# A change to a kernel

A Trainium2 kernel in raw Bass. Each change is traced through the code before it is run; then its result is given, and at the end why.

## The inputs

From the reference program:

~~~python
D_MODEL = 1024
BATCH = 1
SEQ = 256
DEPTH = 1
DEC_BATCH = 8
DEC_SEQ = 4
PAST_LEN = 1024
PAGE_SIZE = 128
CONV_CH = D_MODEL // 2
CONV_K = 3
N_HEADS = 8
N_KV_HEADS = 2
GROUP = N_HEADS // N_KV_HEADS
HEAD_DIM = 64
CMP_STRIDE = 16
CMP_LEN = 2 * CMP_STRIDE
CMP_HIDDEN = 2 * HEAD_DIM
SEL_BLOCK = 64
SEL_TOPN = 16
WINDOW = 512
BAND_BLOCK = 128
Q_BLOCK = 128
ROPE_THETA = 10000.0
PEER_HEADS = 8
PEER_NKEYS = 128
PEER_EXPERTS = PEER_NKEYS * PEER_NKEYS
PEER_QDIM = 256
PEER_HALF = PEER_QDIM // 2
PEER_TOPK = 16
PEER_BLOCK = 128
RMS_EPS = 1e-6
NEG = -1e30
FORCE_BONUS = 1e4
Q_W = N_HEADS * HEAD_DIM
KV_W = N_KV_HEADS * HEAD_DIM
IN_SIZES = (CONV_CH, CONV_CH, CONV_CH, Q_W, KV_W, KV_W, KV_W, KV_W, KV_W, KV_W, 3 * N_HEADS, 2 * D_MODEL)
IN_WIDTH = sum(IN_SIZES)
kernel_name = 'hybrid_shortconv_nsa_peer_step'
~~~

The reference program's inputs, by name, type and shape:

~~~text
x_prompt: float32 [1, 256, 1024]
x_sample: float32 [8, 4, 1024]
cache_cmp_k: float32 [1, 80, 128, 2, 64]
cache_cmp_v: float32 [1, 80, 128, 2, 64]
cache_slc_k: float32 [1, 80, 128, 2, 64]
cache_slc_v: float32 [1, 80, 128, 2, 64]
cache_win_k: float32 [1, 8, 512, 2, 64]
cache_win_v: float32 [1, 8, 512, 2, 64]
state_conv: float32 [1, 8, 2, 512]
page_table: int32 [8, 8]
norm_mix: float32 [1, 1024]
w_in: float32 [1, 1024, 4888]
conv_w: float32 [1, 3, 512]
cmp_pos_k: float32 [1, 32, 64]
cmp_w1_k: float32 [1, 32, 64, 128]
cmp_b1_k: float32 [1, 128]
cmp_w2_k: float32 [1, 128, 64]
cmp_pos_v: float32 [1, 32, 64]
cmp_w1_v: float32 [1, 32, 64, 128]
cmp_b1_v: float32 [1, 128]
cmp_w2_v: float32 [1, 128, 64]
q_norm: float32 [1, 64]
k_norm_cmp: float32 [1, 64]
k_norm_slc: float32 [1, 64]
k_norm_win: float32 [1, 64]
w_out_conv: float32 [1, 512, 1024]
w_out_nsa: float32 [1, 512, 1024]
w_o: float32 [1, 1024, 1024]
norm_ffn: float32 [1, 1024]
peer_wq: float32 [1, 1024, 2048]
peer_sub_keys: float32 [1, 8, 2, 128, 128]
peer_u: float32 [1, 16384, 1024]
peer_v: float32 [1, 16384, 1024]
~~~

## The kernel

This version passes the check below. Parts that the changes do not touch are left out, as marked.

~~~python
from contextlib import ExitStack
import numpy as np
import concourse.bass as bass
from concourse import mybir
D = 1024
SEQ = 256
NB = 8
NQ = 4
PAST = 1024
PAGE = 128
NPOOL = 80
NH, NG, R = 8, 2, 4
HD = 64
# ... lines 14 to 20 left out
P = 128
NS = NB * NQ
NT = SEQ + NS
# ... lines 24 to 27 left out
PAGES = PAST // PAGE
SETB = 4
# ... lines 30 to 45 left out
W_TOK, W_CONV, W_MG, W_YC, W_YN, W_O, W_Q, W_U, W_V, W_END = 0, 12, 24, 40, 44, 48, 56, 72, 200, 328
# ... lines 47 to 52 left out
CONST, NCONST = columns([("iota", P), ("ident", P), ("ones", P), ("cos", 3 * HD), ("sin", 3 * HD), ("causal", 2 * P),
                         ("cmpmask", 32), ("newmask", 2 * NS), ("winmask", NQ), ("ov", NSEL), ("forced", NSEL),
                         ("jp1", NSEL), ("rep", 2 * P), ("gsel", NH), ("iota16", PTOP)])
SMALL, NSMALL = columns([("norm_mix", KC), ("norm_ffn", KC), ("conv_w", 12), ("b1", 2), ("pos", 32),
                         ("state", 4 * NB * 2), ("gain", 12 * HD), ("kcgain", HD), ("w2", 2 * HD)])
ARENA = PK * NT
# ... lines 59 to 65 stand in the diff
                    ("tv", 3 * 128), ("ti", 128), ("ab", 256), ("abf", 256), ("gi", 9 * P), ("z8", 48), ("rr", 2 * NT)])
RT["cand"], RT["eq"] = (0, 2048), (2048, 4096)
assert USED <= HALF * NT, USED
# ... lines 69 to 76 stand in the diff
    return min(max(w_group(j) + 1, 0), GROUPS) * GRP
Q_TILES, U_TILES = 16, PK
POOL_LOW = (Q_TILES + 2, Q_TILES + ROUTE_AT + 2)
# ... lines 80 to 88 left out
def program(nc, A, O):
    with ExitStack() as ctx:
        def sb(name, shape, dt=F32):
            return ctx.enter_context(nc.sbuf_tensor(name, shape, dt))
        def sem(name):
            return ctx.enter_context(nc.semaphore(name))
        ps = ctx.enter_context(nc.psum_tensor("ps", [P, 8, 512], F32))
        with nc.sbuf_tensor("aux", [P, AUX], F32) as aux:
            pass
# ... lines 98 to 102 left out
        h2_hi = sb("h2_hi", [P, KC, NT], F32R)
        mov_hi.append(h2_hi[:, 0:2, :].rearrange("p k n -> p (k n)"))
        mov_lo.append(h2_hi[:, 2:4, :].rearrange("p k n -> p (k n)"))
# ... lines 106 to 111 stand in the diff
        ptab = sb("ptab", [1, 64], I32)
        oh = aux[:, HOT:HOT + 2 * GRP * 2 * P].rearrange("p (i x o c) -> p i x o c", i=2, x=GRP, o=2)
        with nc.sbuf_tensor("arena", [P, ARENA], F32) as arena:
            pass
# ... lines 116 to 122 left out
        bias = aux[:, STATS + 102 + 9 * NH:STATS + 104 + 9 * NH]
# ... lines 124 to 126 left out
        def M(name):
            a, b = SMALL[name]
            return sml[:, a:b]
        def ar(name, lo=0, n=None):
            a, b = AR[name]
            return arena[:, a + lo:(b if n is None else a + lo + n)]
# ... lines 133 to 140 left out
        ident = C("ident")
        rr = ar("rr").rearrange("p (i n) -> p i n", i=2)
        rr2 = rt("rr").rearrange("p (i n) -> p i n", i=2)
        hg = arena[:, 0:KC * NT].rearrange("p (k n) -> p k n", k=KC)
        rows = arena[:, :].rearrange("p (j n) -> p j n", n=NT)
        ptok = ar("b", 0, 3 * QKV).rearrange("p (t c) -> p t c", t=3)
        qn = ar("b", 3 * QKV, 768)
        qr = ar("b", 3 * QKV + 768, 768)
        tmpq = ar("b", 3 * QKV + 1536, 768)
        xsq = ar("b", 0, KC * NT).rearrange("p (k n) -> p k n", k=KC)
        xsq2 = ar("vset", 0, KC * NT).rearrange("p (k n) -> p k n", k=KC)
# ... lines 152 to 161 stand in the diff
        qbn = ar("qbn").rearrange("p (b m) -> p b m", b=NB)
        qbr = ar("qbr").rearrange("p (b m) -> p b m", b=NB)
        ksT, kwT = ar("ksT"), ar("kwT")
        zT = ar("z").rearrange("p (k n) -> p k n", k=4)
        oT = ar("oT").rearrange("p (r n) -> p r n", r=R)
        up = ar("up").rearrange("p (k n) -> p k n", k=4)
        us = ar("us").rearrange("p (k b n) -> p k b n", k=4, b=NB)
        vnew = ar("vnew").rearrange("p (t c) -> p t c", t=3)
        kcT = ar("kcT")
        vc = ar("vc").rearrange("p (b c) -> p b c", c=P)
        sec, hid = ar("sec"), ar("hid")
        kcn = ar("kcn").rearrange("p (t c) -> p t c", c=P)
# ... lines 174 to 177 left out
        S = Sems()
        def low_done(eng, e):
            eng.wait_ge(S["w_low_pool" if on_pool(e) else "w_low"], low_count(e))
        ring_in = [sem(f"ring_in{i}") for i in range(RING)]
        def link_on(eng, s):
            count = [0]
            def link(ins):
                count[0] += 1
                ins.then_inc(s, 1)
# ... lines 187 to 201 stand in the diff
            elif b == 2:
                eng.wait_ge(S["kcn_turned"], 5)
                eng.wait_ge(S["comp_out"], 10)
            elif b:
                eng.wait_ge(S["p_scored"], 4)
            if h == 2:
                eng.dma_start(kplaces[b % 4][2], A["cache_win_kT"][b]).then_inc(S[f"k_in{b % 4}_2"], 16)
                return
            for p in range(4):
                at = b * PAGES + 4 * h + p
                page = eng.value_load(ptab[0:1, at:at + 1], min_val=0, max_val=NPOOL - 1)
                eng.dma_start(kplaces[b % 4][h][:, p * P:(p + 1) * P], A["cache_slc_k"][bass.ds(page, 1)].rearrange("o p c -> (o p) c"))\
# ... lines 214 to 217 left out
        def slot_ready(eng, i):
            eng.wait_ge(ring_in[i % RING], 16 * (i // RING + 1))
        @block.sync
        def _(sp):
            for i in range(4):
                sp.dma_start(xT[:, 2 * i:2 * i + 2, :], A["xT"][:, 2 * i:2 * i + 2, :]).then_inc(S[f"x_in{i}"], 16)
            def load(i):
# ... lines 225 to 228 left out
                if i < W_CONV:
                    w = PIECES[i // 4][1]
                    sp.dma_start(ring[:, i % RING, 0:2 * w], A[f"wtok{i // 4}"][i % 4]).then_inc(ring_in[i % RING], 16)
                    return
                src = A["wT"][i - W_CONV] if i < W_YC else A["wout"][i - W_YC]
                sp.dma_start(ring[:, i % RING, :], src).then_inc(ring_in[i % RING], 16)
            for i in range(W_CONV):
                load(i)
                if i == RING - 1:
                    sp.dma_start(ar("a", 0, 4096), A["w1"]).then_inc(S["w1_in"], 16)
# ... lines 239 to 243 left out
            for i in range(W_CONV, W_U):
# ... lines 245 to 256 left out
                if i == W_YN - 1:
                    sp.dma_start(xT[:, :, :], A["xT"]).then_inc(S["x_again"], 16)
# ... lines 259 to 261 left out
                if i == W_Q - 1:
                    sp.dma_start(rt("sub"), A["sub"]).then_inc(S["sub_in"], 16)
            for j in range(PK):
                low_done(sp, W_U + j - RING - W_Q)
                sp.dma_start(ring[:, j % RING, :], A["uT"][j]).then_inc(ring_in[j % RING], 16)
            for t in range(PK):
                low_done(sp, W_V + t - RING - W_Q)
                sp.dma_start(ring[:, t % RING, :], A["v"][v_tile(t)]).then_inc(ring_in[t % RING], 16)
# ... lines 270 to 277 left out
        def _(pool):
            pool.memset(ar("qbn"), 0.0).then_inc(S["zeroed"], 1)
            pool.memset(ar("qbr"), 0.0).then_inc(S["zeroed"], 1)
            pool.memset(up[:, :, 0:2], 0.0).then_inc(S["zeroed"], 1)
            pool.memset(hid[:, :], 0.0).then_inc(S["zeroed"], 1)
            pool.dma_start(ptab[:, :], A["pages"]).then_inc(S["ptab_in"], 16)
            pool.wait_ge(S["ptab_in"], 16)
            def load_values(s):
                for b4 in range(SETB):
                    b = SETB * s + b4
                    for p in range(PAGES):
                        page = pool.value_load(ptab[0:1, b * PAGES + p:b * PAGES + p + 1], min_val=0, max_val=NPOOL - 1)
                        pool.dma_start(vset[s][:, (b4 * 8 + p) * P:(b4 * 8 + p + 1) * P],
                                       A["cache_slc_v"][bass.ds(page, 1)].rearrange("o p c -> (o p) c")).then_inc(S[f"v_in{s}"], 16)
                    pool.dma_start(vset[s][:, 4096 + b4 * 512:4096 + (b4 + 1) * 512].rearrange("p (t c) -> p t c", t=4),
                                   A["cache_win_v"][b].rearrange("(t p) c -> p t c", p=P)).then_inc(S[f"v_in{s}"], 16)
# ... lines 294 to 301 left out
            pool.wait_ge(S["comp_mm"], 10)
# ... lines 303 to 312 left out
        def _(act):
            act.dma_start(cst[:, :], A["consts"]).then_inc(S["consts_in"], 16)
            act.dma_start(sml[:, :], A["smalls"]).then_inc(S["smalls_in"], 16)
# ... lines 316 to 319 left out
            act.activation(rr[:, 1, :], rr[:, 0, :], ACT.Sqrt).then_inc(S["x_std"], 1)
            act.wait_ge(S["ptab_in"], 16)
            load_chunks(act, 2)
            for p, (c0, w) in enumerate(PIECES):
                act.wait_ge(S["slots_used"], 4 * (p + 1))
                for t, (n0, n) in enumerate(TILES):
                    act.activation(ptok[0:n, t, c0:c0 + w], ps[0:n, 3 * (p % 2) + t, 0:w], ACT.Copy).then_inc(S["tok_copied"], 1)
            def copy_cc(c):
# ... lines 328 to 330 left out
                act.activation(rr[:, 1, :], ps[:, 5, 0:NT], ACT.Copy).then_inc(S["cc_copied"], 1)
            for t, (n0, n) in enumerate(TILES):
# ... lines 333 to 335 left out
                for name, c in (("kc", C_KC), ("vc", C_VC)):
                    act.dma_start(O[name][n0:n0 + n, :], ptok[0:n, t, c:c + P]).then_inc(S["kv_rows_out"], 16)
                act.dma_start(O["vs"][n0:n0 + n, :], ptok[0:n, t, C_VS:C_VS + P]).then_inc(S["rows_out"], 16)
                copy_cc(t)
                act.wait_ge(S["qk_ready"], t + 1)
                act.dma_start(O["ks"][n0:n0 + n, :], qr[0:n, 512:640]).then_inc(S["k_rows_out"], 16)
                for v, src in enumerate([qr[0:n, 640:768], ptok[0:n, t, C_VS + P:C_VS + 2 * P]]):
                    done = S[["k_rows_out", "rows_out"][v]]
                    if t < 2:
                        act.dma_start(O[["kw", "vw"][v]][n0:n0 + n, :], src).then_inc(done, 16)
                    else:
                        act.dma_start(O[["wk", "wv"][v]][:, WINDOW - NQ:WINDOW, :], src).then_inc(done, 16)
                act.wait_ge(S["qk_turned"], t + 1)
                if t < 2:
                    act.activation(qnT[:, :, n0:n0 + n], ps[:, 0, :].rearrange("p (r n) -> p r n", r=R), ACT.Copy)
                    act.activation(qrT[:, :, n0:n0 + n], ps[:, 1, :].rearrange("p (r n) -> p r n", r=R), ACT.Copy)
# ... lines 352 to 358 stand in the diff
                    act.wait_ge(S["zeroed"], 4)
                    for i, q in enumerate((qbn, qbr)):
                        for g in range(NG):
                            for r in range(R):
                                act.activation(
                                    q[64 * g:64 * g + 64, :, 16 * g:16 * g + 16].rearrange("p b (q r) -> p b q r", r=R)[:, :, :, r],
                                    ps[64 * g:64 * g + 64, i, r * P:r * P + NS].rearrange("p (b q) -> p b q", b=NB), ACT.Copy)
                act.activation(ksT[:, n0:n0 + n], ps[:, 2, 0:n], ACT.Copy)
                act.activation(kwT[:, n0:n0 + n], ps[:, 2, P:P + n], ACT.Copy).then_inc(S["qT_copied"], 1)
# ... lines 368 to 370 left out
            act.wait_ge(S["u_ready"], 4)
            cstate = O["cstate"].rearrange("p (k n) -> p k n", k=4)
# ... lines 373 to 381 stand in the diff
                    act.wait_ge(S["kcn_var"], 1)
# ... lines 383 to 393 stand in the diff
                act.wait_ge(S["comp_out"], u + 1)
                if v == 0:
                    act.activation(kcn[0:n, t, :], ps[0:n, 5, 0:P], ACT.Copy).then_inc(S["cmp_copied"], 1)
                elif t < 4:
                    act.activation(vc[0:64, 2 * t:2 * t + 2, :], ps[0:64, 5, 0:256].rearrange("p (b c) -> p b c", b=2), ACT.Copy)\
                        .then_inc(S["cmp_copied"], 1)
                else:
                    act.activation(vc[0:16, 8, :], ps[0:16, 5, 0:P], ACT.Copy).then_inc(S["cmp_copied"], 1)
                if u == 7:
                    for t in range(5):
# ... lines 404 to 409 stand in the diff
                for c in range(4):
                    i = 4 * u + c
                    act.wait_ge(S["slots_used"], W_MG + i + 1)
                    act.activation(mg[:, i, :], ps[:, 6 + i % 2, 0:NT], ACT.Exp, scale=-1.0).then_inc(S["mg_exp"], 1)
                    if c == 0:
# ... lines 415 to 417 left out
                        for i8 in range(8):
                            last = act.activation(sc[:, i8 * nk:(i8 + 1) * nk], sc[:, i8 * nk:(i8 + 1) * nk], ACT.Exp,
                                                  bias=st[:, i8:i8 + 1], accum_out=st[:, 16 + i8:17 + i8])
# ... lines 421 to 423 left out
                act.activation(pT[:, 0:w // 2], ps[:, 0:2, :].rearrange("p b c -> p (b c)")[:, 0:w // 2], ACT.Copy)
                act.activation(pT[0:16, 2048:2560], ps[0:16, 4, :], ACT.Copy).then_inc(S["pT_act"], 1)
                act.wait_ge(S["po_mm"], u + 1)
                act.activation(oT[64 * g:64 * g + 64, :, qt * P:(qt + 1) * P],
                               ps[64 * g:64 * g + 64, 5, :].rearrange("p (r n) -> p r n", r=R), ACT.Copy).then_inc(S["po_copied"], 1)
            def sample_exps(s):
                act.wait_ge(S["sc_max"], s + 1)
                act.activation(sc[:, 1600:1663], sc[:, 1600:1663], ACT.Exp, bias=st[:, 2:3], accum_out=st[:, 10:11]).then_inc(S["sc_exp"], 1)
                act.wait_ge(S["ss_max"], s + 1)
                act.activation(sc[:, 0:1056], sc[:, 0:1056], ACT.Exp, bias=st[:, 0:1], accum_out=st[:, 8:9])
                act.activation(sc[:, 1056:1600], sc[:, 1056:1600], ACT.Exp, bias=st[:, 1:2], accum_out=st[:, 9:10]).then_inc(S["ss_exp"], 1)
# ... lines 435 to 453 stand in the diff
                if e >= 2:
                    act.wait_ge(S["hi_used"], e - 1)
                    low_done(act, e - 2)
                act.activation(w_hi[e % 2][:, :], ring[:, (W_Q + e) % RING, :], ACT.Copy).then_inc(S["w_high"], 1)
            for k in range(KC):
# ... lines 459 to 461 left out
                act.activation(hg_hi[:, k, :], hg[:, k, :], ACT.Copy).then_inc(S["hg_high"], 1)
# ... lines 463 to 468 left out
            for i in range(Q_TILES):
                w_high(i + 2)
                if i < KC:
                    act.wait_ge(S["h2_ready"], i + 1)
                    act.activation(h2_hi[:, i, :], hg[:, i, :], ACT.Copy).then_inc(S["h2_high"], 1)
            for t, (n0, n) in enumerate(TILES):
# ... lines 475 to 477 left out
                act.activation(rt("sp")[:, t * 2048:t * 2048 + w], ps[:, b0:b0 + 4, :].rearrange("p b c -> p (b c)")[:, 0:w], ACT.Copy)\
# ... lines 479 to 498 left out
            def mov_high(pp):
# ... lines 500 to 502 left out
                act.activation(mov_hi[pp % 2][:, :], arena[:, 2 * pp * NT:(2 * pp + 2) * NT], ACT.Copy).then_inc(S["mov_high"], 1)
# ... lines 504 to 527 left out
        def _(dve):
            link = link_on(dve, S["dve_order"])
            def mean_square(rr):
                dve.tensor_scalar(rr[:, 0, :], ps[:, 0, 0:NT], 1.0 / D, EPS, ALU.mult, ALU.add).then_inc(S["x_var"], 1)
            def scaled(out, k, gain, rr):
                return dve.scalar_tensor_tensor(out=out[:, k, :], in0=xT[:, k, :], scalar=gain[:, k:k + 1], in1=rr[:, 0, :],
# ... lines 534 to 537 left out
            mean_square(rr)
            dve.wait_ge(S["x_std"], 1)
            link(dve.reciprocal(rr[:, 0, :], rr[:, 1, :]))
# ... lines 541 to 546 stand in the diff
                dve.wait_ge(S["tok_copied"], 3 + t + 1)
                if t:
                    dve.wait_ge(S["qk_turned"], t)
                    dve.wait_ge(S["k_rows_out"], 32 * t)
                qk = ptok[0:n, t, 0:768]
                link(dve.tensor_tensor(tmpq[0:n, :], qk, qk, ALU.mult))
                link(dve.tensor_reduce(st[0:n, 0:12], heads(tmpq[0:n, :]), AX.X, ALU.add))
                dve.tensor_scalar(st[0:n, 0:12], st[0:n, 0:12], 1.0 / HD, EPS, ALU.mult, ALU.add).then_inc(S["qk_var"], 1)
# ... lines 555 to 557 left out
                link(dve.tensor_tensor(qn[0:n, :], qn[0:n, :], M("gain")[0:n, :], ALU.mult))
# ... lines 559 to 563 left out
                dve.tensor_tensor(qr[0:n, :], qr[0:n, :], tmpq[0:n, :], ALU.add).then_inc(S["qk_ready"], 1)
            cw = M("conv_w").rearrange("p (k c) -> p k c", k=3)
            def conv(c):
                dve.wait_ge(S["cc_copied"], c + 1)
                dve.wait_ge(S["slots_used"], W_CONV + 3 * c + 2)
                dve.tensor_tensor(up[:, c, 2:258], ps[:, 6, 0:SEQ], rr[:, 1, 0:SEQ], ALU.mult)
                dve.tensor_tensor(us[:, c, :, 2:6], ps[:, 6, SEQ:NT].rearrange("p (b n) -> p b n", b=NB),
                                  rr[:, 1, SEQ:NT].rearrange("p (b n) -> p b n", b=NB), ALU.mult).then_inc(S["u_ready"], 1)
                dve.wait_ge(S["u_ready"], c + 1)
                z_p, z_s = zT[:, c, 0:SEQ], zT[:, c, SEQ:NT].rearrange("p (b n) -> p b n", b=NB)
                dve.tensor_scalar(z_p, up[:, c, 0:SEQ], cw[:, 0, c:c + 1], None, ALU.mult)
                link(dve.tensor_scalar(z_s, us[:, c, :, 0:4], cw[:, 0, c:c + 1], None, ALU.mult))
                for k in (1, 2):
                    dve.scalar_tensor_tensor(out=z_p, in0=up[:, c, k:k + SEQ], scalar=cw[:, k, c:c + 1], in1=z_p, op0=ALU.mult, op1=ALU.add)
                    link(dve.scalar_tensor_tensor(out=z_s, in0=us[:, c, :, k:k + 4], scalar=cw[:, k, c:c + 1], in1=z_s, op0=ALU.mult, op1=ALU.add))
                dve.wait_ge(S["slots_used"], W_CONV + 3 * c + 3)
                dve.tensor_tensor(zT[:, c, :], ps[:, 7, 0:NT], zT[:, c, :], ALU.mult).then_inc(S["z_ready"], 1)
# ... lines 581 to 585 left out
            for t, (n0, n) in enumerate(TILES):
                dve.tensor_copy(vnew[0:n, t, :], ptok[0:n, t, C_VS:C_VS + 2 * P]).then_inc(S["vnew_ready"], 1)
            dve.wait_ge(S["gate_exp"], 3)
# ... lines 589 to 602 stand in the diff
                    continue
                dve.wait_ge(S["cmp_copied"], 5)
                k2 = kcn.rearrange("p t (g d) -> p (t g) d", d=HD)
                sq = ar("b", 0, 5 * P).rearrange("p (g d) -> p g d", d=HD)
                for n, lo, hi in ((P, 0, 8), (16, 8, 10)):
# ... lines 608 to 610 left out
                    link(dve.tensor_reduce(st[0:n, lo:hi], sq[0:n, lo:hi], AX.X, ALU.add))
                dve.tensor_scalar(st[:, 0:10], st[:, 0:10], 1.0 / HD, EPS, ALU.mult, ALU.add).then_inc(S["kcn_var"], 1)
                dve.wait_ge(S["kcn_std"], 1)
                link(dve.reciprocal(st[:, 0:10], st[:, 16:26]))
                for n, lo, hi in ((P, 0, 8), (16, 8, 10)):
                    link(dve.tensor_tensor(k2[0:n, lo:hi], k2[0:n, lo:hi], over(st[0:n, lo:hi], 2, HD), ALU.mult))
                    dve.tensor_tensor(k2[0:n, lo:hi], k2[0:n, lo:hi], over(M("kcgain")[0:n, :], 1, hi - lo), ALU.mult).then_inc(S["kcn_ready"], 1)
            for u in range(4):
# ... lines 619 to 623 left out
                cs = st[:, 32:96].rearrange("p (r c) -> p r c", r=R)
                link(dve.scalar_tensor_tensor(out=cs, in0=ps[:, 4, 0:64].rearrange("p (r c) -> p r c", r=R), scalar=SCALE,
                                              in1=over(C("cmpmask")[:, 16 * qt:16 * qt + 16], 1, R), op0=ALU.mult, op1=ALU.add))
# ... lines 627 to 649 left out
                dve.tensor_copy(pT[:, w // 2:w], ps[:, 0:4, :].rearrange("p b c -> p (b c)")[:, w // 2:w]).then_inc(S["pT_dve"], 1)
# ... lines 651 to 655 left out
            for s in range(2):
# ... lines 657 to 659 left out
                dve.tensor_reduce(rg[:, 3 * s:3 * s + 3], t24.rearrange("p e b -> p b e"), AX.X, ALU.add).then_inc(S["rg_ready"], 1)
# ... lines 661 to 666 left out
            def gate_conv(chunks):
                for m in chunks:
                    y_product(W_YC, m)
                    dve.tensor_tensor(mg[:, m, :], ps[:, 4 + m % 2, 0:NT], mg[:, m, :], ALU.mult).then_inc(S["yc_used"], 1)
            for s in range(2):
# ... lines 672 to 677 left out
                nm = C("newmask")[:, NS * s:NS * s + NS]
                dve.scalar_tensor_tensor(out=sc[:, 1024:1056], in0=ps[:, 3, 0:32], scalar=SCALE, in1=nm, op0=ALU.mult, op1=ALU.add)
                dve.scalar_tensor_tensor(out=sc[:, 1568:1600], in0=ps[:, 3, 32:64], scalar=SCALE, in1=nm, op0=ALU.mult, op1=ALU.add)
                link(dve.tensor_scalar(sc[:, 1056:1568], ps[:, 2, :], SCALE, None, ALU.mult))
                link(dve.tensor_tensor(sc[:, 1056:1060], sc[:, 1056:1060], C("winmask"), ALU.add))
                link(dve.tensor_reduce(st[:, 1:2], sc[:, 1056:1600], AX.X, ALU.max, negate=True))
                dve.wait_ge(S["sc_exp"], s + 1)
                link(dve.reciprocal(st[:, 10:11], st[:, 10:11]))
                dve.tensor_scalar(cn, cn, st[:, 10:11], None, ALU.mult).then_inc(S["cn_ready"], 1)
                dve.wait_ge(S["cn_turned"], s + 1)
# ... lines 688 to 695 stand in the diff
                link(dve.tensor_reduce(st[:, 12:13], blk, AX.X, ALU.min))
                link(dve.scalar_tensor_tensor(out=eq, in0=blk, scalar=st[:, 12:13], in1=C("jp1"), op0=ALU.is_equal, op1=ALU.mult))
                link(dve.tensor_reduce(st[:, 13:14], eq, AX.X, ALU.max))
                link(dve.tensor_scalar(eq, C("jp1"), st[:, 13:14], NEG, ALU.is_equal, ALU.mult))
                link(dve.scalar_tensor_tensor(out=sc[:, 0:1024].rearrange("p (j c) -> p j c", c=BLK),
                                              in0=ps[:, 0:2, :].rearrange("p b c -> p (b c)").rearrange("p (j c) -> p j c", c=BLK),
                                              scalar=SCALE, in1=over(eq[:, 0:16], 2, BLK), op0=ALU.mult, op1=ALU.add))
                dve.tensor_reduce(st[:, 0:1], sc[:, 0:1056], AX.X, ALU.max, negate=True).then_inc(S["ss_max"], 1)
                dve.wait_ge(S["ss_exp"], s + 1)
                link(dve.reciprocal(st[:, 8:10], st[:, 8:10]))
                link(dve.tensor_tensor(st[:, 8:10], st[:, 8:10], rg[:, 3 * s + 1:3 * s + 3], ALU.mult))
# ... lines 707 to 720 stand in the diff
                    dve.wait_ge(S["merged"], m)
                link(dve.tensor_tensor(mt, ps[:, 4 + m % 2, 0:NT], mg[:, 8 + m, :], ALU.mult))
                dve.tensor_tensor(mg[:, m, :], mg[:, m, :], mt, ALU.add).then_inc(S["merged"], 1)
# ... lines 724 to 730 left out
            for m in range(KC):
                dve.wait_ge(S["slots_used"], W_O + m + 1)
                dve.tensor_tensor(xT[:, m, :], xT[:, m, :], ps[:, 2 + m % 2, 0:NT], ALU.add).then_inc(S["x1_ready"], 1)
                dve.wait_ge(S["x1_ready"], m + 1)
                dve.tensor_scalar(hg[:, m, :], xT[:, m, :], M("norm_ffn")[:, m:m + 1], None, ALU.mult).then_inc(S["hg_ready"], 1)
# ... lines 736 to 851 left out
            for dh in range(2):
                dve.wait_ge(S["lo_used"], Q_TILES + U_TILES + PK - 1 + dh)
                for m in range(4):
                    x = xT[:, 4 * dh + m, :]
                    dve.tensor_tensor(x, x, ps[:, VBANK[dh][m], 0:NT], ALU.add).then_inc(S["y_ready"], 1)
        @block.tensor
        def _(pe):
# ... lines 859 to 884 left out
            def conv_chunks(c):
# ... lines 886 to 890 left out
                if c:
                    pe.wait_ge(S["u_ready"], c)
# ... lines 893 to 921 stand in the diff
                else:
                    pe.wait_ge(S["qT_copied"], t)
                for i, q in enumerate((qn, qr)):
                    for r in range(R):
                        pe.transpose(ps[:, i, r * P:r * P + n], q[0:n, r * P:(r + 1) * P], ident[0:n, 0:n])
                if t < 2:
                    for v, c in enumerate((C_KC, C_VC)):
                        pe.transpose(ps[:, 2, (2 + v) * P:(3 + v) * P], ptok[:, t, c:c + P], ident)
# ... lines 930 to 941 stand in the diff
                pe.wait_ge(S["hid_ready"], u + 1)
                if u:
                    pe.wait_ge(S["cmp_copied"], u)
                w2 = M("w2")[:, v * HD:(v + 1) * HD]
                if v == 0 or t == 4:
                    for g in range(NG):
                        last = pe.matmul(ps[0:n, 5, g * HD:(g + 1) * HD], hid[:, g * n:(g + 1) * n], w2, start=True, stop=True)
                else:
                    for b in range(2):
                        for g in range(NG):
# ... lines 952 to 971 stand in the diff
            for u in range(4):
                qt, g = u // 2, u % 2
# ... lines 974 to 979 left out
                for r in range(R):
                    pe.matmul(ps[:, 4, 16 * r:16 * r + 16], qnT[lane, r, n0:n0 + P], kcT[lane, 4 * P:4 * P + 16], start=True, stop=True)
# ... lines 982 to 990 left out
                for i in range(8):
                    for kt in range(qt + 1):
                        x = i * (qt + 1) + kt
                        pe.transpose(flat[:, x * P:(x + 1) * P], sc[:, x * P:(x + 1) * P], ident)
                for r in range(R):
# ... lines 996 to 1015 left out
            def score(s):
                if s:
                    pe.wait_ge(S["spT_act"], s)
                    pe.wait_ge(S["spT_dve"], s)
                for b4 in range(SETB):
                    b = SETB * s + b4
                    rows = slice(32 * b4, 32 * b4 + 32)
                    pe.matmul(ps[rows, 3, 0:NS], qbr[:, b, :], ksT[:, SEQ:NT], start=True, stop=True)
                    pe.matmul(ps[rows, 3, NS:2 * NS], qbr[:, b, :], kwT[:, SEQ:NT], start=True, stop=True)
# ... lines 1025 to 1028 left out
            def turn_compressed(s):
                pe.wait_ge(S["cn_ready"], s + 1)
                pe.transpose(ps[0:63, 3, 128:256], sc[:, 1600:1663], ident).then_inc(S["cn_turned"], 1)
            def block_scores(s):
                pe.wait_ge(S["p4_ready"], s + 1)
                pe.matmul(ps[:, 3, 256:256 + NSEL], pT[0:63, 2080:2208], C("ov")[0:63, :], start=True, stop=True).then_inc(S["blk_mm"], 1)
            def conv_out(chunks):
                for m in chunks:
                    if m >= 2:
                        pe.wait_ge(S["yc_used"], m - 1)
                    last = project(W_YC + m // 2, 4 + m % 2, zT, 4, (m % 2) * 512)
                    last.then_inc(S["slots_used" if m % 2 else "y_even"], 1)
            def turn_weights(s):
                pe.wait_ge(S["s_weights"], s + 1)
                for i in range(12):
                    c0 = i * P if i < 8 else 1056 + (i - 8) * P
                    pe.transpose(ps[:, i // 4, (i % 4) * P:(i % 4 + 1) * P], sc[:, c0:c0 + P], ident)
# ... lines 1046 to 1070 stand in the diff
            turn_compressed(0)
            block_scores(0)
# ... lines 1073 to 1089 stand in the diff
                if m >= 2:
                    pe.wait_ge(S["merged"], m - 1)
                last = project(W_YN + m // 2, 4 + m % 2, oT, 4, (m % 2) * 512)
# ... lines 1093 to 1101 left out
            def split_tile(e, bank, mov_hi, mov_lo):
                pe.wait_ge(S["w_high"], e + 1)
                for k in range(KC):
                    if e == 0:
                        pe.wait_ge(S["hg_low"], k + 1)
                    for mov in (mov_hi, mov_lo):
                        last = pe.matmul(ps[:, bank, 0:NT], w_hi[e % 2][:, k * P:(k + 1) * P], mov[:, k, :],
                                         start=(k == 0 and mov is mov_hi), stop=False, skip_group_check=True)
# ... lines 1110 to 1194 left out
def constants():
# ... lines 1196 to 1200 left out
    pos = np.concatenate([np.arange(SEQ), np.tile(PAST + np.arange(NQ), NB)]).astype(f)
# ... lines 1202 to 1239 left out
def kernel(x_prompt, x_sample, cache_cmp_k, cache_cmp_v, cache_slc_k, cache_slc_v, cache_win_k, cache_win_v, state_conv,
# ... lines 1241 to 1248 left out
    cut = np.cumsum([0, 512, 512, 512, 512, P, P, P, P, P, P, 24, 2048])
    cb, cc, ch, q, kc, vc, ks, vs, kw, vw, ng, mg = (w[:, cut[i]:cut[i + 1]] for i in range(12))
# ... lines 1251 to 1263 left out
    w1 = np.stack([a(cmp_w1_k)[0], a(cmp_w1_v)[0]])
    feed["w1"] = w1.reshape(2, 16, 2 * HD, P).transpose(2, 0, 1, 3).reshape(P, 4096)
    pos = np.stack([a(cmp_pos_k)[0], a(cmp_pos_v)[0]])
    state = a(state_conv)[0].reshape(NB, 2, 4, P).transpose(3, 2, 0, 1).reshape(P, 4 * NB * 2)
    gain = np.concatenate([np.tile(a(q_norm)[0], 8), np.tile(a(k_norm_slc)[0], 2), np.tile(a(k_norm_win)[0], 2)])
    feed["smalls"] = np.concatenate([
        a(norm_mix)[0].reshape(KC, P).T, a(norm_ffn)[0].reshape(KC, P).T,
        a(conv_w)[0].reshape(3, 4, P).transpose(2, 0, 1).reshape(P, 12), np.stack([a(cmp_b1_k)[0], a(cmp_b1_v)[0]], 1),
        pos.reshape(2, 16, 2 * HD).transpose(2, 0, 1).reshape(P, 32), state, np.tile(gain, (P, 1)),
# ... lines 1273 to 1287 left out
    arrays, A, O = {}, {}, {}
    for name, v in feed.items():
        v = np.ascontiguousarray(v)
        arrays["in_" + name] = v
        A[name] = nc.dram_tensor("in_" + name, v.shape, mybir.dt.from_np(v.dtype), kind="ExternalInput").ap()
    shapes = {"yT": (P, KC, NT), "kc": (NT, P), "vc": (NT, P), "ks": (NT, P), "vs": (NT, P), "kw": (SEQ, P), "vw": (SEQ, P),
              "wk": (NB, WINDOW, P), "wv": (NB, WINDOW, P), "cstate": (P, 4 * 18)}
    for name, shape in shapes.items():
        O[name] = nc.dram_tensor("out_" + name, shape, F32, kind="ExternalOutput").ap()
# ... lines 1297 to 1308 left out
~~~

## The check

Each version is built for the chip and then run in the instruction-level simulator with its race detector on. The run must end, and the outputs must be finite and agree with the reference within bounds. A version can fail by a data race, a semaphore race, a deadlock, NaN or inf, wrong values, a read of memory that it has not written, or a refusal by the build. The simulator fills memory that was never written with NaN and refuses most reads of bytes that still belong to an earlier tile.

## Change 1, to the kernel above

~~~diff
--- before.py
+++ after.py
@@ -59,7 +59,7 @@
 AR, USED = columns([("a", 10752), ("b", 6984), ("qnT", 1024), ("qrT", 1024), ("qbn", 256), ("qbr", 256), ("ksT", NT),
                     ("kwT", NT), ("z", 4 * NT), ("oT", 4 * NT), ("up", 4 * 258), ("us", 4 * NB * 6), ("vnew", 768),
                     ("kcT", 4 * P + 16), ("vc", 9 * P), ("sec", 256), ("hid", 256), ("kcn", 5 * P),
-                    ("vset", 6144), ("kring", 1536), ("xcp", 512), ("rr", 2 * NT)])
+                    ("vset", 6144), ("kring", 1536), ("xcp", 544), ("rr", 2 * NT)])
 assert USED <= ARENA, (USED, ARENA)
 UP0 = HALF * NT
 RT, USED = columns([("qq", 16 * NT), ("sub", 2048), ("sp", 3 * 2048), ("lv", 256), ("li", 256), ("lf", 256),
@@ -69,8 +69,13 @@
 STATS = NCONST + NSMALL
 LISTS, HOT = P, P + 3 * NT
 AUX = max(STATS + 96 + 9 * NH + 8, HOT + 2 * GRP * 2 * P)
-UNITS = [(t, v) for v in range(2) for t in range(5)]
+UNITS = [(t, v) for v in range(2) for t in (4, 0, 1, 2, 3)]
 PAGED = [u for u, (t, v) in enumerate(UNITS) if t < 4]
+XCS = 5
+def mm_count(u):
+    return {1: 1, 2: 2, 0: 3}[u] if u < 3 else u + 1
+def comp_bank(u):
+    return (0, 4, 3, 1, 2)[u % 5]
 def w_group(j):
     return j - ROUTE_AT
 def weighed_before(j):
@@ -106,6 +111,8 @@
         with nc.sbuf_tensor("xT", [P, KC, NT], F32) as xT:
             pass
         h2_lo = sb("h2_lo", [P, KC, NT], F32R)
+        with nc.sbuf_tensor("xc_more", [P, 2 * 2048], F32) as xc_more:
+            pass
         w_hi, w_lo = [None] * 2, [None] * 2
         for i in range(2):
             w_hi[i], w_lo[i] = sb(f"w_hi{i}", [P, 1024], F32R), sb(f"w_lo{i}", [P, 1024], F32R)
@@ -152,10 +159,12 @@
         mg = ar("b", 0, 16 * NT).rearrange("p (k n) -> p k n", k=16)
         mt = ar("b", 16 * NT, NT)
         w1 = ar("a", 0, 4096).rearrange("p (v k f) -> p v k f", v=2, k=16)
-        xc = ar("a", 4096, 6144).rearrange("p (i j k g c) -> p i j k g c", i=3, j=16, k=8, g=NG)
-        xcp = ar("xcp").rearrange("p (v k g c) -> p v k g c", v=2, k=8, g=NG)
+        xc = [x.rearrange("p (j k g c) -> p j k g c", j=16, k=8, g=NG) for x in
+              [ar("a", 4096 + 2048 * i, 2048) for i in range(3)] + [xc_more[:, 2048 * i:2048 * i + 2048] for i in range(2)]]
+        xcp = ar("xcp").rearrange("p (v k x) -> p v k x", v=2, k=8)
         sc = ar("a", 0, 2048)
         pT = ar("a", 2048, 2560)
+        ow = ar("a", 2048 + 2208, P)
         vset = [ar("vset"), ar("a", 4608, 6144)]
         qnT = ar("qnT").rearrange("p (r n) -> p r n", r=R)
         qrT = ar("qrT").rearrange("p (r n) -> p r n", r=R)
@@ -187,15 +196,15 @@
                 eng.wait_ge(s, count[0])
             return link
         kplaces = [[ar("kring", 512 * h, 512) for h in range(3)], [ar("qnT", 512 * h, 512) for h in range(3)],
-                   [ar("up", 0, 512), ar("up", 512, 512), ar("kcn", 0, 512)], [ar("qnT", 1536, 512), ar("xcp"), ar("sec", 0, 512)]]
+                   [ar("up", 0, 512), ar("up", 512, 512), ar("kcn", 0, 512)], [ar("qnT", 1536, 512), ar("xcp", 0, 512), ar("sec", 0, 512)]]
         def load_chunks(eng, i):
             t, v = UNITS[PAGED[i]]
-            if i >= 3:
-                eng.wait_ge(S["comp_mm"], PAGED[i - 3] + 1)
+            if i >= XCS:
+                eng.wait_ge(S["comp_mm"], mm_count(PAGED[i - XCS]))
             for j in range(16):
                 page = eng.value_load(ptab[0:1, 16 * t + j:16 * t + j + 1], min_val=0, max_val=NPOOL - 1)
-                eng.dma_start(xc[:, i % 3, j, :, :, :].rearrange("p k g c -> p (k g c)"),
-                              A["cache_cmp_" + "kv"[v]][bass.ds(page, 1)].rearrange("o p c -> (o p) c")).then_inc(S[f"xc_in{i % 6}"], 16)
+                eng.dma_start(xc[i % XCS][:, j, :, :, :].rearrange("p k g c -> p (k g c)"),
+                              A["cache_cmp_" + "kv"[v]][bass.ds(page, 1)].rearrange("o p c -> (o p) c")).then_inc(S[f"xc_in{i}"], 16)
         def load_keys(eng, b, h):
             if b >= 4:
                 eng.wait_ge(S["k_scored"], 3 * (b - 4) + h + 1)
@@ -352,7 +361,7 @@
                     for v in range(2):
                         for g in range(NG):
                             for s2 in range(2):
-                                act.activation(xcp[64 * s2:64 * s2 + 64, v, :, g, 8 * t:8 * t + 8],
+                                act.activation(xcp[64 * s2:64 * s2 + 64, v, :, 16 * g + 8 * t:16 * g + 8 * t + 8],
                                                ps[64 * g:64 * g + 64, 2, 256 + v * P:256 + (v + 1) * P]
                                                .rearrange("p (c k s) -> p s k c", k=8, s=2)[:, s2, :, :], ACT.Copy)
                 else:
@@ -373,9 +382,6 @@
             act.dma_start(cstate[:, :, 0:2], up[:, :, 256:258]).then_inc(S["conv_out"], 16)
             for k in range(4):
                 act.dma_start(cstate[:, k, 2:18].rearrange("p (b n) -> p b n", b=NB), us[:, k, :, 4:6]).then_inc(S["conv_out"], 16)
-            for name, count in (("kv_rows_out", 6), ("rows_out", 6), ("k_rows_out", 6), ("conv_out", 5)):
-                act.wait_ge(S[name], 16 * count)
-            act.wait_ge(S["vnew_ready"], 3)
             for u, (t, v) in enumerate(UNITS):
                 n = P if t < 4 else 16
                 if u == 6:
@@ -383,11 +389,15 @@
                     act.activation(st[:, 16:26], st[:, 0:10], ACT.Sqrt).then_inc(S["kcn_std"], 1)
                 if u:
                     act.wait_ge(S["hid_ready"], u)
-                act.wait_ge(S["comp_mm"], u + 1)
-                act.activation(sec[:, 0:2 * n], ps[:, 3 + u % 2, 256:256 + 2 * n], ACT.Copy).then_inc(S["sec_copied"], 1)
+                act.wait_ge(S["comp_mm"], mm_count(max(u, 0)))
+                act.activation(sec[:, 0:2 * n], ps[:, comp_bank(u), 256:256 + 2 * n], ACT.Copy).then_inc(S["sec_copied"], 1)
                 act.wait_ge(S["hid_sum"], u + 1)
                 if u:
                     act.wait_ge(S["comp_out"], u)
+                if u % 5 == 0:
+                    act.wait_ge(S["bias_ready"], v + 1)
+                if u == 8:
+                    act.wait_ge(S["conv_out"], 16 * 5)
                 L = 64 if t < 4 else 16
                 view = lambda x: x[:, 0:2 * n].rearrange("p (g c) -> p g c", c=L)[:, :, 0:L - 1]
                 act.activation(view(hid), view(sec), ACT.Gelu, bias=bias[:, v:v + 1]).then_inc(S["hid_ready"], 1)
@@ -404,6 +414,9 @@
                         n = P if t < 4 else 16
                         act.wait_ge(S["kcn_turned"], t + 1)
                         act.activation(kcT[:, t * P:t * P + n], ps[:, 6 + t % 2, 0:n], ACT.Copy).then_inc(S["kcT_copied"], 1)
+            for name, count in (("kv_rows_out", 6), ("rows_out", 6), ("k_rows_out", 6)):
+                act.wait_ge(S[name], 16 * count)
+            act.wait_ge(S["vnew_ready"], 3)
             for u in range(4):
                 qt, g = u // 2, u % 2
                 nk = P * (qt + 1)
@@ -435,19 +448,23 @@
             def copy_weights(s):
                 act.wait_ge(S["sp_turned"], s + 1)
                 act.activation(pT[:, 0:1024], ps[:, 0:2, :].rearrange("p b c -> p (b c)"), ACT.Copy).then_inc(S["spT_act"], 1)
+            def copy_values(s):
+                act.wait_ge(S["so_mm"], s + 1)
+                act.activation(ow, ps[:, 7, 0:P], ACT.Copy).then_inc(S["so_kept"], 1)
             def copy_heads(s):
-                act.wait_ge(S["so_mm"], s + 1)
+                act.wait_ge(S["so_turned"], s + 1)
                 for g in range(NG):
-                    for r in range(R):
-                        last = act.activation(
-                            oT[64 * g:64 * g + 64, r, SEQ + 16 * s:SEQ + 16 * s + 16].rearrange("p (b q) -> p b q", b=SETB),
-                            ps[64 * g:64 * g + 64, 7, 0:P].rearrange("p (b g q r) -> p b g q r", b=SETB, g=NG, q=NQ)[:, :, g, :, r], ACT.Copy)
+                    last = act.activation(
+                        oT[64 * g:64 * g + 64, :, SEQ + 16 * s:SEQ + 16 * s + 16].rearrange("p r (b q) -> p r b q", b=SETB),
+                        ps[64 * g:64 * g + 64, 7, P:2 * P].rearrange("p (b g q r) -> p g r b q", b=SETB, g=NG, q=NQ)[:, g, :, :, :], ACT.Copy)
                 last.then_inc(S["so_copied"], 1)
             sample_exps(0)
             copy_weights(0)
+            copy_values(0)
             sample_exps(1)
             copy_heads(0)
             copy_weights(1)
+            copy_values(1)
             copy_heads(1)
             def w_high(e):
                 act.wait_ge(ring_in[(W_Q + e) % RING], 16 * ((W_Q + e) // RING + 1))
@@ -541,6 +558,7 @@
             for k in range(KC):
                 scaled(xT, k, M("norm_mix"), rr).then_inc(S["h_ready"], 1)
             dve.wait_ge(S["zeroed"], 4)
+            dve.tensor_copy(xcp[:, :, :, 32:34], M("pos").rearrange("p (v h k) -> p v k h", v=2, h=2)).then_inc(S["pos_in"], 1)
             dve.tensor_copy(us[:, :, :, 0:2], M("state").rearrange("p (k b n) -> p k b n", k=4, b=NB))
             heads = lambda x: x.rearrange("p (h d) -> p h d", d=HD)
             def head_rows(t, n):
@@ -589,14 +607,15 @@
             for t, (n0, n) in enumerate(TILES):
                 link(dve.tensor_scalar(sg[0:n, t, :], sg[0:n, t, :], 1.0, None, ALU.add))
                 dve.reciprocal(sg[0:n, t, :], sg[0:n, t, :]).then_inc(S["gate_ready"], 1)
-            dve.wait_ge(S["cbias_mm"], 1)
-            dve.tensor_tensor(bias[:, :], ps[:, 7, 0:2], M("b1"), ALU.add)
             for u, (t, v) in enumerate(UNITS):
                 n = P if t < 4 else 16
-                dve.wait_ge(S["comp_mm"], u + 1)
+                dve.wait_ge(S["comp_mm"], mm_count(u))
                 dve.wait_ge(S["sec_copied"], u + 1)
                 L = 64 if t < 4 else 16
-                f = ps[:, 3 + u % 2, 0:2 * n].rearrange("p (g c) -> p g c", c=L)
+                if t == 4:
+                    link(dve.tensor_tensor(bias[:, v:v + 1], ps[:, comp_bank(u), 32:33], M("b1")[:, v:v + 1], ALU.add))
+                    dve.tensor_tensor(bias[:, v:v + 1], ps[:, comp_bank(u), 289:290], bias[:, v:v + 1], ALU.add).then_inc(S["bias_ready"], 1)
+                f = ps[:, comp_bank(u), 0:2 * n].rearrange("p (g c) -> p g c", c=L)
                 s3 = sec[:, 0:2 * n].rearrange("p (g c) -> p g c", c=L)
                 dve.tensor_tensor(s3[:, :, 0:L - 1], f[:, :, 0:L - 1], s3[:, :, 1:L], ALU.add).then_inc(S["hid_sum"], 1)
                 if u != 5:
@@ -688,8 +707,7 @@
                 g32, p4 = pT[0:63, 2048:2080], pT[0:63, 2080:2208]
                 link(dve.tensor_reduce(g32, ps[0:63, 3, 128:256].rearrange("p (a r) -> p a r", r=R), AX.X, ALU.add))
                 dve.tensor_copy(p4.rearrange("p (a r) -> p a r", r=R), over(g32, 2, R)).then_inc(S["p4_ready"], 1)
-                if s == 0:
-                    gate_conv((0, 1))
+                gate_conv((0, 1) if s == 0 else (4,))
                 dve.wait_ge(S["blk_mm"], s + 1)
                 blk, eq = st[:, 32:49], st[:, 52:69]
                 link(dve.tensor_tensor(blk, ps[:, 3, 256:273], C("forced"), ALU.add))
@@ -707,14 +725,14 @@
                 dve.tensor_scalar(cg, cn, rg[:, 3 * s:3 * s + 1], None, ALU.mult)
                 dve.tensor_scalar(sc[:, 0:1056], sc[:, 0:1056], st[:, 8:9], None, ALU.mult)
                 dve.tensor_scalar(sc[:, 1056:1600], sc[:, 1056:1600], st[:, 9:10], None, ALU.mult).then_inc(S["s_weights"], 1)
-                gate_conv((2, 3) if s == 0 else (4, 5))
+                gate_conv((2, 3) if s == 0 else (5, 6))
                 dve.wait_ge(S["sp_turned"], s + 1)
                 if s:
                     dve.wait_ge(S["so_mm"], s)
                 dve.tensor_copy(pT[:, 1024:1536], ps[:, 2, :])
                 dve.tensor_copy(pT[0:32, 1536:1792], ps[0:32, 3, 0:256])
                 dve.tensor_copy(pT[0:63, 1792:1920], ps[0:63, 3, 256:384]).then_inc(S["spT_dve"], 1)
-            gate_conv((6, 7))
+            gate_conv((7,))
             for m in range(KC):
                 y_product(W_YN, m)
                 if m:
@@ -893,29 +911,35 @@
                 project(W_CONV + 3 * c + 1, 6, xT).then_inc(S["slots_used"], 1)
                 if c:
                     pe.wait_ge(S["z_ready"], c)
+                if c == 3:
+                    pe.wait_ge(S["qT_copied"], 3)
+                    comp_in(0)
                 project(W_CONV + 3 * c + 2, 7, xT).then_inc(S["slots_used"], 1)
-            def comp_in(u):
+            def comp_in(u, halves=(0, 1)):
                 t, v = UNITS[u]
-                if u == 0:
+                if u == 1:
                     pe.wait_ge(S["w1_in"], 16)
                 if t < 4:
                     i = PAGED.index(u)
-                    pe.wait_ge(S[f"xc_in{i % 6}"], 256 * (i // 6 + 1))
-                if u >= 2:
-                    pe.wait_ge(S["hid_sum"], u - 1)
-                for half in range(2):
+                    pe.wait_ge(S[f"xc_in{i}"], 256)
+                elif v == 0:
+                    pe.wait_ge(S["pos_in"], 1)
+                if u >= 5:
+                    pe.wait_ge(S["hid_sum"], u - 4)
+                for half in halves:
                     for k in range(8):
                         if t < 4:
-                            src = xc[:, i % 3, :, k, :, :].rearrange("p j g c -> p g j c")
-                            dst = ps[:, 3 + u % 2, 256 * half:256 * half + 256].rearrange("p (g j c) -> p g j c", g=NG, j=16)
+                            src = xc[i % XCS][:, :, k, :, :].rearrange("p j g c -> p g j c")
+                            dst = ps[:, comp_bank(u), 256 * half:256 * half + 256].rearrange("p (g j c) -> p g j c", g=NG, j=16)
                         else:
-                            src, dst = xcp[:, v, k, :, :], ps[:, 3 + u % 2, 256 * half:256 * half + 32].rearrange("p (g c) -> p g c", g=NG)
+                            src, dst = xcp[:, v, k, :], ps[:, comp_bank(u), 256 * half:256 * half + 34]
                         last = pe.matmul(dst, w1[:, v, 8 * half + k, :], src, start=(k == 0), stop=(k == 7))
-                last.then_inc(S["comp_mm"], 1)
+                if halves[-1]:
+                    last.then_inc(S["comp_mm"], 1)
             for t, (n0, n) in enumerate(TILES):
                 conv_chunks(t)
                 if t < 2:
-                    comp_in(t)
+                    comp_in(1 + t)
                 pe.wait_ge(S["qk_ready"], t + 1)
                 if t == 0:
                     pe.wait_ge(S["tok_copied"], 9)
@@ -930,12 +954,6 @@
                 pe.transpose(ps[:, 2, 0:n], qr[0:n, 512:640], ident[0:n, 0:n])
                 pe.transpose(ps[:, 2, P:P + n], qr[0:n, 640:768], ident[0:n, 0:n]).then_inc(S["qk_turned"], 1)
             conv_chunks(3)
-            pe.wait_ge(S["z_ready"], 4)
-            for v in range(2):
-                for k in range(16):
-                    last = pe.matmul(ps[:, 7, v:v + 1], w1[:, v, k, :], M("pos")[:, 16 * v + k:16 * v + k + 1], start=(k == 0), stop=(k == 15))
-            last.then_inc(S["cbias_mm"], 1)
-            pe.wait_ge(S["qT_copied"], 3)
             def comp_out(u):
                 t, v = UNITS[u]
                 n = P if t < 4 else 16
@@ -952,20 +970,38 @@
                             last = pe.matmul(ps[0:64, 5, b * P + g * HD:b * P + (g + 1) * HD], hid[:, g * P + b * 64:g * P + b * 64 + 64], w2,
                                              start=True, stop=True)
                 last.then_inc(S["comp_out"], 1)
-            for u in range(2, 10):
-                comp_in(u)
-                if u == 2:
-                    comp_out(0)
-                comp_out(u - 1)
-                if u == 9:
-                    comp_out(9)
-                if u == 8:
-                    for t in range(5):
-                        n = P if t < 4 else 16
-                        pe.wait_ge(S["kcn_ready"], 1 if t < 4 else 2)
-                        if t >= 2:
-                            pe.wait_ge(S["kcT_copied"], t - 1)
-                        pe.transpose(ps[:, 6 + t % 2, 0:n], kcn[0:n, t, :], ident[0:n, 0:n]).then_inc(S["kcn_turned"], 1)
+            def turn_keys():
+                for t in range(5):
+                    n = P if t < 4 else 16
+                    pe.wait_ge(S["kcn_ready"], 1 if t < 4 else 2)
+                    if t >= 2:
+                        pe.wait_ge(S["kcT_copied"], t - 1)
+                    pe.transpose(ps[:, 6 + t % 2, 0:n], kcn[0:n, t, :], ident[0:n, 0:n]).then_inc(S["kcn_turned"], 1)
+            comp_in(3, (0,))
+            pe.wait_ge(S["z_ready"], 4)
+            comp_out(0)
+            comp_in(3, (1,))
+            comp_out(1)
+            comp_in(4, (0,))
+            comp_out(2)
+            comp_in(4, (1,))
+            comp_out(3)
+            comp_in(5)
+            comp_out(4)
+            comp_in(6, (0,))
+            comp_out(5)
+            comp_in(6, (1,))
+            comp_in(7, (0,))
+            comp_out(6)
+            comp_in(7, (1,))
+            comp_in(8, (0,))
+            comp_out(7)
+            turn_keys()
+            comp_in(8, (1,))
+            comp_in(9, (0,))
+            comp_out(8)
+            comp_in(9, (1,))
+            comp_out(9)
             pe.wait_ge(S["kcT_copied"], 5)
             pe.wait_ge(S["cmp_copied"], 10)
             pe.wait_ge(S["vnew_ready"], 3)
@@ -1046,25 +1082,29 @@
                 pe.transpose(ps[0:32, 3, 0:P], sc[:, 1024:1056], ident)
                 pe.transpose(ps[0:32, 3, P:2 * P], sc[:, 1568:1600], ident)
                 pe.transpose(ps[0:63, 3, 2 * P:3 * P], sc[:, 1664:1727], ident).then_inc(S["sp_turned"], 1)
-            def weigh_values(s, b4):
-                if b4 == 0:
-                    if s:
-                        pe.wait_ge(S["so_copied"], s)
-                    pe.wait_ge(S["spT_act"], s + 1)
-                    pe.wait_ge(S["spT_dve"], s + 1)
-                    pe.wait_ge(S[f"v_in{s}"], 16 * 9 * SETB)
-                    o = ps[:, 7, 0:P]
-                    pe.matmul(o, vnew[0:NS, 2, 0:P], pT[0:NS, 1536:1664], start=True, stop=False, skip_group_check=True)
-                    pe.matmul(o, vnew[0:NS, 2, P:2 * P], pT[0:NS, 1664:1792], start=False, stop=False, skip_group_check=True)
-                b = SETB * s + b4
-                o = ps[:, 7, 32 * b4:32 * b4 + 32]
-                pe.matmul(o, vc[0:63, b, :], pT[0:63, 1792 + 32 * b4:1824 + 32 * b4], start=False, stop=False, skip_group_check=True)
-                for i in range(12):
-                    v0 = (8 * b4 + i) * P if i < 8 else 4096 + (4 * b4 + i - 8) * P
-                    last = pe.matmul(o, vset[s][:, v0:v0 + P], pT[:, i * P + 32 * b4:i * P + 32 * b4 + 32], start=False,
-                                     stop=(b4 == 3 and i == 11), skip_group_check=True)
-                if b4 == 3:
-                    last.then_inc(S["so_mm"], 1)
+            def weigh_values(s):
+                if s:
+                    pe.wait_ge(S["so_copied"], s)
+                pe.wait_ge(S["spT_act"], s + 1)
+                pe.wait_ge(S["spT_dve"], s + 1)
+                pe.wait_ge(S[f"v_in{s}"], 16 * 9 * SETB)
+                o = ps[:, 7, 0:P]
+                pe.matmul(o, pT[0:NS, 1536:1664], vnew[0:NS, 2, 0:P], start=True, stop=False, skip_group_check=True)
+                pe.matmul(o, pT[0:NS, 1664:1792], vnew[0:NS, 2, P:2 * P], start=False, stop=False, skip_group_check=True)
+                for i in range(13):
+                    for b4 in range(SETB):
+                        o = ps[32 * b4:32 * b4 + 32, 7, 0:P]
+                        if i == 12:
+                            last = pe.matmul(o, pT[0:63, 1792 + 32 * b4:1824 + 32 * b4], vc[0:63, SETB * s + b4, :], start=False, stop=True,
+                                             skip_group_check=True)
+                            continue
+                        v0 = (8 * b4 + i) * P if i < 8 else 4096 + (4 * b4 + i - 8) * P
+                        pe.matmul(o, pT[:, i * P + 32 * b4:i * P + 32 * b4 + 32], vset[s][:, v0:v0 + P], start=False, stop=False,
+                                  skip_group_check=True)
+                last.then_inc(S["so_mm"], 1)
+            def turn_values(s):
+                pe.wait_ge(S["so_kept"], s + 1)
+                pe.transpose(ps[:, 7, P:2 * P], ow, ident).then_inc(S["so_turned"], 1)
             score(0)
             pe.wait_ge(S["rg_ready"], 2)
             conv_out((0, 1))
@@ -1073,17 +1113,17 @@
             conv_out((2, 3))
             turn_weights(0)
             score(1)
-            weigh_values(0, 0)
+            weigh_values(0)
+            conv_out((4,))
+            turn_values(0)
             turn_compressed(1)
-            weigh_values(0, 1)
+            conv_out((5,))
             block_scores(1)
-            weigh_values(0, 2)
-            weigh_values(0, 3)
-            conv_out((4, 5))
+            conv_out((6,))
             turn_weights(1)
-            conv_out((6, 7))
-            for b4 in range(SETB):
-                weigh_values(1, b4)
+            conv_out((7,))
+            weigh_values(1)
+            turn_values(1)
             pe.wait_ge(S["so_copied"], 2)
             pe.wait_ge(S["yc_used"], KC)
             for m in range(KC):
~~~

### Trace

1. Diff, hunk by hunk.
- `AR`: `xcp` 512 to 544 columns, `rr` moves by 32.
- `UNITS` reordered to t = 4,0,1,2,3; `XCS`, `mm_count`, `comp_bank` new.
- `xc_more` is opened and closed before `w_hi`/`w_lo`.
- `xc` is now five places; `xcp` has 34 columns per (v,k); `ow` lies inside `pT`.
- `load_chunks`: five slots, one semaphore `xc_in{i}` per load.
- ACT: xcp index, output-row waits moved, `bias_ready`, `conv_out` at u=8, `copy_values`, new `copy_heads`.
- DVE: pos columns into xcp, bias per v, `gate_conv` split differently.
- PE: `comp_in(0)` inside conv_chunks(3), half units, `turn_keys`, `weigh_values` with operands exchanged, `turn_values`.

2. Space. The AR sum is 10752+6984+1024+1024+256+256+288+288+1152+1152+1032+192+768+528+1152+256+256+640+6144+1536+544+576 = 36800. The W table gives 128 U tiles, so with PK = 128 ARENA is 128·288 = 36864. The margin is 64 columns, or 256 bytes, and the assertion holds. `xc_more` is 4096 floats, exactly the four 1024-float tensors allocated after it, so the peak does not rise.

3. Aliasing of `xc_more`. Could w_hi be written while chunks 3 or 4 are still read? `w_high` runs on ACT after `copy_heads(1)`, which waits `so_turned` 2, and PE reaches that after every `comp_in`. Slots 3 and 4 load with no wait, as first contents. Closed. The line that writes w_lo is left out.

4. Slot reuse. PAGED = [1,2,3,4,6,7,8,9]. Issue order of completed units on PE is 1, 2, 0, 3, 4, 5..., so comp_mm is 1, 2, 3, 4..., which is what `mm_count` returns. Load 5 goes to slot 0 and waits 1 (unit 1); load 6 waits 2; load 7 waits `mm_count(3)` = 4. `halves[-1]` is 0 for `(0,)`, so the first half does not increment. Each load has 16 DMAs of 16, and PE waits 256. Since no two loads share a semaphore, no mixed increments can meet a wait.

5. xcp contents. For each (v,k), columns 16g+8t+c are filled by ACT for t = 0,1 with [64,8,8] on both sides; columns 32:34 come from DVE's pos copy, shape [P,2,8,2] on both sides. The feed puts pos at 16v+8h+k, which the rearrange `(v h k)` reads. `comp_in(0)` waits `pos_in` 1 and `qT_copied` 3, so all 34 columns exist. Unit 0 omits the `w1_in` wait, but `comp_in(1)` made it earlier on the same engine.

6. Bias. Half 0 with pos column 32 lands at bank column 32; half 1 with column 33 lands at 256+33 = 289. DVE adds exactly 32:33 and 289:290, with `link` between them, and each instruction has only one PSUM input. ACT waits `bias_ready` v+1 before the Gelu at u = 0 and 5. At u=5 DVE writes column 1 while earlier Gelus used column 0: disjoint bytes.

7. Banks of units: 0→0, 1→4, 2→3, 3→1, 4→2. Bank 0 is free after `qT_copied` 3, since ACT has then read banks 0 to 2. Banks 4 and 3 are first used at t=0 and t=1. Does bank 4 still hold token piece 1? conv_chunks(0) writes bank 5, the last of that piece's three banks to be copied; its own wait is on left-out lines, so this is not fully visible. Reuse: u≥5 waits `hid_sum` u−4, the DVE read of unit u−5, which itself follows `sec_copied`. Unit 5 on bank 0 waits 1, unit 9 on bank 2 waits 5. Ordered. Bank 5 for `comp_out(0)` follows `z_ready` 4, hence the last cc copy.

8. Progress through the units. comp_out(0) needs hid_ready 1: comp_mm 3, hid_sum 1, bias 1, all available. comp_out(3) needs comp_mm 4, issued by `comp_in(3,(1,))`. comp_out(4) needs 5, from `comp_in(4,(1,))`. comp_out(5) needs 6. comp_out(6): ACT first waits kcn_var, for which DVE waits cmp_copied 5, which is units 0 to 4, precisely all v=0 units. comp_mm 7 is issued before it. comp_out(7) needs 8, issued. `turn_keys` waits kcT_copied, and ACT does those copies at u=7 after comp_out 8. comp_out(8) needs 9, comp_out(9) needs 10: both issued before. No cycle appears.

9. hid padding. Unit 0 writes columns 0:15 and 16:31 of a zeroed `hid`; units with L=64 skip 63, 127, 191, 255, which nobody writes. At u=5 columns 15 and 31 hold finite old values. The rows they feed are row 15 of vc[..., 8], a padding chunk. In kcn row 15 is zero, and EPS keeps its reciprocal finite.

10. Moved output waits. May ptok or qr be overwritten while the row DMAs read? DVE's `sq` covers b 0:640, the q and ks columns of t=0; those DMAs read the kc/vc/vs/vw columns beyond the 768 of `qk`, or qr at 3·QKV+768. mg, which does cover ptok, is written only after the moved waits. `up` is overwritten by load_keys b=2, which waits comp_out 10; ACT's `conv_out` wait at u=8 precedes hid_ready 9, thus that count. Covered.

11. `weigh_values`. pT is now the stationary operand: [32,128] gives M=128, the start clears bank 7 over all four quadrants, and the two first matmuls set columns 0:128. Then pT[:, 32 columns] gives M=32 at partitions 32·b4, as `score` already places its outputs. The Trainium skill's PSUM page puts the bits per quadrant and column, so each later matmul adds. K pairs match: 32/32, 63/63, 128/128. The result is [row, channel]; `turn_values` makes [channel, row] in columns 128:256, and `(b g q r) -> p g r b q` picks g, leaving r,b,q to match oT.

12. `ow` is pT 2208:2336, directly after p4's 2080:2208, ending before vset[1] at 4608 (ow ends at 4384). copy_values(1) overwrites it after copy_heads(0) waited `so_turned` 1. Bank 7: transpose waits `so_kept`, weigh(1) waits `so_copied` 1. No PE write meets an ACT read.

13. Sample progress. conv_out(4) needs yc_used 3; DVE's chunks 0 to 3 finish before spT_dve 1, already waited. turn_values(0) needs copy_values(0), needing so_mm 1, issued. ACT then reaches sample_exps(1), freeing cn_ready 2. DVE's `gate_conv((4,))` has its product; block_scores(1) follows p4_ready; conv_out(6) needs yc_used 5, given by chunk 4. The products for DVE's (5,6) were issued before turn_weights(1); conv_out(7) needs 6. ACT's copy_weights(1) overwrites pT after so_mm 1. All meet.

14. Weighing. Every traced wait has an earlier producer and no value error shows. The riskiest new access is the early reuse of banks 0 to 4 by `comp_in`, closed by `pe.wait_ge(S["hid_sum"], u - 4)` and `qT_copied` 3. What stays open is left-out lines: the w_lo writer, the load_chunks callers, the bank 5 wait, the semaphore total. The forecast is a pass.

Verdict before the run: it passes the check (chance of passing: 83 in 100).

### Result

The version passed the check. It also gave the right result on a Trainium2 chip.

## Why change 1 passed

A near version deadlocked:

~~~text
DeadlockException: Deadlock detected!
simulate(): machine quiescent with 42 timeline(s) still parked — deadlock:
  core 0 I-3055: parked on SemWait { wait: SyncWait { sync_type: semaphore, id: 115, ant_name: Some("comp_mm"), wait_mode: sem_ge_imm, wait_value: Some(4), wait_reg: None }, receive_overhead_ns: 8 }
  core 0 I-4631: parked on SemWait { wait: SyncWait { sync_type: semaphore, id: 118, ant_name: Some("comp_out"), wait_mode: sem_ge_imm, wait_value: Some(1), wait_reg: None }, receive_overhead_ns: 8 }
[cut]
~~~

From that version to this one (the hunks that bear on the fault; 2 others are left out):

~~~diff
--- before.py
+++ after.py
@@ -76,5 +76,5 @@
     return {1: 1, 2: 2, 0: 3}[u] if u < 3 else u + 1
 def comp_bank(u):
-    return 3 + u % 2 if u else 0
+    return (0, 4, 3, 1, 2)[u % 5]
 def w_group(j):
     return j - ROUTE_AT
@@ -922,7 +925,7 @@
                 elif v == 0:
                     pe.wait_ge(S["pos_in"], 1)
-                if u >= 3:
-                    pe.wait_ge(S["hid_sum"], u - 1)
-                for half in range(2):
+                if u >= 5:
+                    pe.wait_ge(S["hid_sum"], u - 4)
+                for half in halves:
                     for k in range(8):
                         if t < 4:
@@ -951,8 +955,4 @@
                 pe.transpose(ps[:, 2, P:P + n], qr[0:n, 640:768], ident[0:n, 0:n]).then_inc(S["qk_turned"], 1)
             conv_chunks(3)
-            pe.wait_ge(S["qT_copied"], 3)
-            comp_in(0)
-            comp_in(3)
-            pe.wait_ge(S["z_ready"], 4)
             def comp_out(u):
                 t, v = UNITS[u]
@@ -971,20 +971,36 @@
                                              start=True, stop=True)
                 last.then_inc(S["comp_out"], 1)
+            def turn_keys():
+                for t in range(5):
+                    n = P if t < 4 else 16
+                    pe.wait_ge(S["kcn_ready"], 1 if t < 4 else 2)
+                    if t >= 2:
+                        pe.wait_ge(S["kcT_copied"], t - 1)
+                    pe.transpose(ps[:, 6 + t % 2, 0:n], kcn[0:n, t, :], ident[0:n, 0:n]).then_inc(S["kcn_turned"], 1)
+            comp_in(3, (0,))
+            pe.wait_ge(S["z_ready"], 4)
             comp_out(0)
+            comp_in(3, (1,))
             comp_out(1)
-            for u in range(4, 10):
-                comp_in(u)
-                if u == 4:
-                    comp_out(2)
-                comp_out(u - 1)
-                if u == 9:
-                    comp_out(9)
-                if u == 8:
-                    for t in range(5):
-                        n = P if t < 4 else 16
-                        pe.wait_ge(S["kcn_ready"], 1 if t < 4 else 2)
-                        if t >= 2:
-                            pe.wait_ge(S["kcT_copied"], t - 1)
-                        pe.transpose(ps[:, 6 + t % 2, 0:n], kcn[0:n, t, :], ident[0:n, 0:n]).then_inc(S["kcn_turned"], 1)
+            comp_in(4, (0,))
+            comp_out(2)
+            comp_in(4, (1,))
+            comp_out(3)
+            comp_in(5)
+            comp_out(4)
+            comp_in(6, (0,))
+            comp_out(5)
+            comp_in(6, (1,))
+            comp_in(7, (0,))
+            comp_out(6)
+            comp_in(7, (1,))
+            comp_in(8, (0,))
+            comp_out(7)
+            turn_keys()
+            comp_in(8, (1,))
+            comp_in(9, (0,))
+            comp_out(8)
+            comp_in(9, (1,))
+            comp_out(9)
             pe.wait_ge(S["kcT_copied"], 5)
             pe.wait_ge(S["cmp_copied"], 10)
~~~

The place most easily broken is `comp_in(3, (0,))`, which PE issues before `comp_out(0)`. At unit 0 ACT gives `hid_ready` 1, then stops at `act.wait_ge(S["comp_out"], u + 1)`. So `sec_copied` 2, and with it `hid_sum` 2, cannot come until `comp_out(0)` has run. What keeps this right is `if u >= 5:` with `pe.wait_ge(S["hid_sum"], u - 4)`: units 0 to 4 have five different banks in `(0, 4, 3, 1, 2)[u % 5]`, so unit 3 needs no earlier sum.

The near version used `3 + u % 2 if u else 0`. Unit 3 shared bank 4 with unit 1 and waited `hid_sum` 2, ahead of `comp_out(0)`. The cycle is PE on `hid_sum`, DVE on `sec_copied`, ACT on `comp_out`, PE. The message fits: a `comp_out` 1 wait is likely ACT at unit 0, and a `comp_mm` 4 wait is likely `load_chunks` for load 7, since unit 3 never finished. The PE line is cut.

In this version the first `hid_sum` wait is 1, at unit 5, and unit 9 waits 5, each after enough `comp_out` calls. The rule comes from the code: an in-order engine must not wait for something that depends on its own later instruction.

The trace in hindsight. Steps 7 and 8 decided it. Step 7 recounts rightly the banks and the waits (unit 5 on 1, unit 9 on 5), but only as ordering of bank reuse. Step 8 follows mostly `comp_mm` and does not set ACT's `comp_out` u+1 wait against the `hid_sum` waits in `comp_in`, the link that deadlocked the near version; its "No cycle appears" is true, with that link untested. Step 2's 36800 and step 4's completion order 1, 2, 0, 3 recount correctly. Steps 3, 7 and 14 left doubts on hidden lines: the w_lo writer, the bank 5 wait, the `load_chunks` callers and the semaphore total. The passing simulator and chip runs show no fault from them, without showing those lines.

To carry over. When units of a pipelined loop are issued earlier or share PSUM banks differently, check for each bank-reuse wait whether its producer, through the other engines, needs an instruction that the waiting engine issues later.
